# A change to a kernel

A Trainium2 kernel in raw Bass. Each change is traced through the code before it is run; then its result is given, and at the end why.

## The inputs

From the reference program:

~~~python
D_MODEL = 1024
BATCH = 1
SEQ = 256
DEPTH = 2
GRID_W = 64
CTX_LEN = 256
N_Q_HEADS = 8
N_KV_HEADS = 2
HEAD_DIM = 64
ATTN_WIDTH = N_Q_HEADS * HEAD_DIM
KV_WIDTH = N_KV_HEADS * HEAD_DIM
Q_BLOCK = 128
ROPE_THETA = 10000.0
POOL_WINDOWS = (2, 4, 8, 16)
N_POOL_GROUPS = 4
POOL_GROUP_DIM = 128
POOL_WIDTH = N_POOL_GROUPS * POOL_GROUP_DIM
MIX_IN_WIDTH = ATTN_WIDTH + 2 * KV_WIDTH + POOL_WIDTH
MIX_OUT_WIDTH = ATTN_WIDTH + POOL_WIDTH
CONV_WIDTH = D_MODEL
CONV_K = 3
N_EXPERTS = 16
EXPERT_FF = 1024
CAPACITY_FACTOR = 2
NORM_EPS = 1e-6
DEEPNORM_ALPHA = (2 * DEPTH) ** 0.25
DEEPNORM_BETA = (8 * DEPTH) ** -0.25
H_A = 8
NOPE = 64
ROPE_D = 32
V_A = 64
Q_LORA = 256
KV_LORA = 128
W_A = H_A * V_A
H_B = 8
HD_B = 64
W_B = H_B * HD_B
H_C = 8
HD_C = 64
W_C = H_C * HD_C
DECAY_LORA = 64
AAA_LORA = 64
MV_LORA = 32
SHIFT_COLS = 3 * W_C + DECAY_LORA + AAA_LORA
RWKV_DECAY_SCALE = 0.606531
GN_EPS = 64e-5
EPS = 1e-6
NEG_INF = -1e30
IN_COLS = sum(IN_SIZES)
def setup_inputs(seed=0):
    out = dict(first_inputs(seed))
    for name, value in second_inputs(seed + 1).items():
        if name != "x":
            out[name + "_2"] = value
    return out
def setup_inputs(seed=0):
    import zlib
    import numpy as np
    out = dict(_drawn_inputs(seed))
    spreads = {}
    factors = {'ctx': 8.0,
     'c_ctx': 3.175,
     'b_mod': 5.926,
     'q_norm_g': 8.0,
     'k_norm_g': 8.0,
     'pool_scale': 8.0,
     'mla_qa_g_2': 8.0,
     'mla_kva_g_2': 8.0,
     'mla_q_g_2': 8.0,
     'mla_knope_g_2': 8.0,
     'mla_krope_g_2': 8.0,
     'fox_q_g_2': 8.0,
     'fox_k_g_2': 8.0,
     'rwkv_k_k_2': 4.613,
     'rwkv_lnx_g_2': 6.202,
     'rwkv_lnx_b_2': 6.457}
    for name, (base, spread) in spreads.items():
        noise = np.random.default_rng([zlib.crc32(name.encode()), seed]).standard_normal(out[name].shape)
        drawn = base * np.exp(spread * noise) if base else spread * noise
        out[name] = __import__('jax').numpy.asarray(drawn.astype(out[name].dtype))
    for name, factor in factors.items():
        out[name] = (out[name] * factor).astype(out[name].dtype)
    return out
~~~

## The kernel

This version passes the check below. Parts that the changes do not touch are left out, as marked.

~~~python
from contextlib import ExitStack
import numpy as np
import concourse.bass as bass
from concourse import mybir
F32 = mybir.dt.float32
U32 = mybir.dt.uint32
ALU = mybir.AluOpType
ACT = mybir.ActivationFunctionType
AX_X = mybir.AxisListType.X
P = 128
T = 256
TT = T // P
D = 1024
KD = D // P
# ... lines 15 to 18 left out
HALF = 512
# ... lines 20 to 31 left out
LEVELS = 6
# ... lines 33 to 40 left out
BRANCHES = (2, 0, 1)
# ... lines 42 to 53 left out
    parts, at = [], {}
# ... lines 55 to 64 left out
    parts, at = [], {}
# ... lines 66 to 87 left out
    parts, at = [], {}
# ... lines 89 to 108 left out
    parts, at = [], {}
# ... lines 110 to 124 left out
    parts, at = [], {}
# ... lines 126 to 160 left out
    def up(self, *key):
        self.value += 1
        self.marks[key] = self.value
        return self.handle, 1
    def again(self, *key):
        return self.handle, 1
    def at(self, *key):
        return self.handle, self.marks.get(key, 1)
# ... lines 169 to 177 left out
MOD_GROUPS = {"front": [(0, j) for j in range(4)],
# ... lines 179 to 186 left out
MOD_BEHIND = (("early", 0, 1), ("early", 1, 2), ("late", 0, 2), ("late", 2, 4), ("late", 4, 6), ("late", 6, 6))
# ... lines 188 to 201 left out
    def modulation(group, first=0, end=None):
# ... lines 203 to 252 left out
def two_block_program(nc, w, out, cum_rows, marks, order):
# ... lines 254 to 259 left out
    for n, (key, _) in enumerate(order):
# ... lines 261 to 271 left out
        before = latest.get(place[n])
# ... lines 273 to 276 left out
    for key, shape in order:
# ... lines 278 to 284 left out
    with ExitStack() as ctx:
        def sb(name, cols, dt=F32):
            return ctx.enter_context(nc.sbuf_tensor(name, [P, cols], dt))
# ... lines 288 to 299 left out
        ps_t = ctx.enter_context(nc.psum_tensor("ps", [P, 8 * HALF], F32))
        def bank(b, n=HALF):
            return ps_t[:, b * HALF:b * HALF + n]
# ... lines 303 to 311 left out
        class Scratch:
            def __init__(self, at=0):
                self.top = at
            def take(self, cols, *dims):
                v = arena[:, self.top:self.top + cols]
                self.top += cols
                assert self.top <= ARENA, self.top
                if len(dims) == 1:
                    v = v.rearrange("p (a n) -> p a n", a=dims[0])
                if len(dims) == 2:
                    v = v.rearrange("p (a b n) -> p a b n", a=dims[0], b=dims[1])
                if len(dims) == 3:
                    v = v.rearrange("p (a b c n) -> p a b c n", a=dims[0], b=dims[1], c=dims[2])
                return v
        signals = {}
        def S(name):
            if name not in signals:
                handle = ctx.enter_context(nc.semaphore(name))
                signals[name] = Signal(handle, marks.setdefault(name, {}))
            return signals[name]
        landed = [ctx.enter_context(nc.semaphore(f"weights_landed{s}")) for s in range(WIDE + 2)]
        used = ctx.enter_context(nc.semaphore("weights_used"))
# ... lines 334 to 343 left out
        def slot(key, *dims):
            k, n = view[key] or (EG, D)
            return room(number[key], k * n).rearrange("p (k n) -> p k n", k=k)
        def has_landed(key):
            n = number[key]
            return landed[place[n]], arrived[n]
        def consumed(key):
            return used, number[key] + 1
# ... lines 352 to 359 left out
        m0.update(prob=sc.take(1024, 2), prob_t=sc.take(1024, 2), stat=sc.take(64))
# ... lines 361 to 363 left out
        m0.update(ut=sc.take(2048, KD), uc=sc.take(2048, KD))
        m0.update(sq=sc.take(512), sd=sc.take(512), xn=sc.take(512), t1=sc.take(512), t2=sc.take(512))
# ... lines 366 to 375 left out
        ff.update(wk=Scratch().take(256), chosen=Scratch(256).take(256), rank=Scratch(512).take(256), ut=Scratch(4096).take(2048, KD))
# ... lines 377 to 408 left out
        s2 = dict(ht=sc.take(2048, KD), oc=sc.take(1024, 4))
        low = sc.top
        s2.update(rkv=sc.take(3072, 3, 4), wal=sc.take(256))
        raw0 = sc.top
        s2.update(raw=sc.take(2 * 4 * 257, 2, 4), diff=sc.take(1024, 4), vd=sc.take(256), nu=sc.take(1024, 4))
        v_first = gate_t[:, 0:1024].rearrange("p (j t) -> p j t", j=4)
        merged = ln_t[:, :].rearrange("p (k t) -> p k t", k=KD)
# ... lines 416 to 419 left out
        for n in ("lw", "L", "a", "kk", "kmod", "eLm", "eN", "eH", "tmp"):
            rw[n] = sc.take(512)
        sg = Scratch(x0)
        rw.update(gb=sg.take(1024, 4, 2), gk=sg.take(1024, 4, 2))
        rw.update(eL=sc.take(512), kr=sc.take(1024, 2, 2, 2))
        b0 = sc.top
        rw.update(bt=sc.take(512, 2), kt=sc.take(512, 2), bh=sc.take(512, 2), kh=sc.take(512, 2), bonus=sc.take(512))
        rw.update(inv=sc.take(1024, 2, 2, 4))
        g0 = sc.top
        rw.update(prod=sc.take(512, 2, 4), lev0=sc.take(512, 4, 2), wk=sc.take(1024, 4, 2), v_tok=sc.take(512, 4, 2),
                  bh_tok=sc.take(512, 4, 2), kh_tok=sc.take(512, 4, 2), y=sc.take(512, 2), z=sc.take(512, 2),
                  odd=sc.take(256, 2, 2), even=sc.take(384, 3, 2), state=sc.take(256, 2, 2))
        rw["gh"] = Scratch(g0).take(1024, 4, 2)
        rw["lev1"] = Scratch(b0).take(512, 4, 2)
# ... lines 434 to 436 left out
        keep = Scratch(21760)
        oa, gates_kept = keep.take(1024, 4), keep.take(2048, KD)
        pairs = [(jj, tt) for tt in range(2) for jj in range(2)]
        sc = Scratch(low)
        at2 = dict(oa=oa, ob=gate_t[:, D:2 * D].rearrange("p (j t) -> p j t", j=4), cq=sc.take(512, 2), ckv=sc.take(256),
                   q=sc.take(2048, 8), k=sc.take(2048, 8), v=sc.take(1024, TT), fq=sc.take(1024, 4), fk=sc.take(1024, 4),
                   fv=sc.take(1024, TT))
        at2_sq = sc.top
        at2.update(sq=sc.take(1024, 2), sd=sc.take(1024, 2))
        ff_at = sc.top
        at2.update(xn=sc.take(512), t1=sc.take(512), t2=sc.take(512), score=sc.take(768, 2), prob=sc.take(768, 2),
                   prob_t=sc.take(768, 2), stat=sc.take(64))
        tk = dict(lat=at2["prob_t"].rearrange("p a n -> p (a n)").rearrange("p (a n) -> p a n", a=TT),
                  q=[at2[n].rearrange("p a n -> p (a n)").rearrange("p (h n) -> p h n", h=H2) for n in ("score", "prob")],
                  k=[x.rearrange("p (h n) -> p h n", h=H2) for x in (at2["prob_t"].rearrange("p a n -> p (a n)"), Scratch(ff_at).take(768))],
                  fq=[at2["sd"][:, a] for a in range(TT)], fk=[sc.take(512), Scratch(ff_at + 768).take(512)],
                  sq=at2["sq"].rearrange("p a n -> p (a n)"), ss=sc.take(64, 8), lat_ss=sc.take(8), gate=sc.take(48, 3),
                  t1=Scratch(at2_sq + 768).take(256, H2), t2=Scratch(ff_at + 1280).take(256, H2), rows=at2["cq"][0:16, 0, 0:P])
        at2["cum"] = Scratch(at2_sq).take(2048, TT * H2)
        at2["decay"] = Scratch(ff_at).take(1536, 2, 2)
        at2["mt"] = at2["t2"]
        merge_late = sc.take(3072, 12)
        assert sc.top <= 21760, sc.top
        late = at2["fk"].rearrange("p j t -> p (j t)")
# ... lines 461 to 466 stand in the diff
            if b == 2:
                return merge_late[:, 2 * i:2 * i + 2]
            if i >= 2:
                return merge_late[:, 4 + 2 * i:6 + 2 * i]
            return tab2[:, n_second + i * 2 * T:n_second + (i + 1) * 2 * T].rearrange("p (j t) -> p j t", j=2)
        def merge_done(l, b, i):
            if b == 0:
                return S("fill_act").at(l, 6 + i)
            if b == 1 and i < 2:
                return S("fill_act").at(l, 10 + i)
            return S("weave_act").at(l, 6 + i if b == 2 else 8 + i)
        def fill_jobs(l):
            jobs = [(("in", l, "gate_c"), i, s2["oc"][:, 2 * i:2 * i + 2]) for i in range(2)]
# ... lines 480 to 501 left out
        def made_in(name, a):
            if name == "q":
                o = 0 if a else 4 * HALF
                return ps_t[:, o:o + 768].rearrange("p (h n) -> p h n", h=H2)
# ... lines 506 to 521 left out
        def _(sp):
            n = 0
            while n < len(order):
                key, shape = order[n]
                if occupant[n] is not None:
                    sp.wait_ge(used, occupant[n] + 1)
                elif n >= widened:
                    sp.wait_ge(*consumed(("mix_in", 2)))
                    sp.wait_ge(*S("norm_dve").at("out", ("first", 2)))
                if key[0] == "expert":
                    _, layer, s = key
                    src = w["experts"][layer][s // (3 * KD), s % (3 * KD)]
                    if place[n] == HALVED:
                        sp.wait_ge(*S("post_pool").at("h", layer, 1))
                        for i, part in enumerate(halves_of(n)):
                            sp.dma_start(part, src[:, i * 2 * D:(i + 1) * 2 * D]).then_inc(landed[HALVED], 16)
                    else:
                        if place[n] == WHOLE:
                            sp.wait_ge(*S("post_act").at("centered", layer))
                        sp.dma_start(room(n, EG * D), src).then_inc(landed[place[n]], 16)
# ... lines 542 to 554 left out
            for a in range(TT):
                sp.wait_ge(*S("second_dve").at("residual", 1, a))
# ... lines 557 to 559 left out
        def _(act):
# ... lines 561 to 566 left out
            def mod_part(l, j):
                if (l, j) != mod_unit((l, j))[-1]:
                    return
                act.wait_ge(*consumed(("mod", l, j)))
                if mod_before((l, j), 2):
                    act.wait_ge(*S("mod_pe").at("fold", *mod_before((l, j), 2)))
                A(parts[mod_half((l, j))], bank(mod_bank((l, j))), ACT.Copy).then_inc(*S("mod_act").up("part", l, j))
            def turned(name, dst, a, scale, bias):
                act.wait_ge(*S("turn_pe").at(name, a, 0))
                for k in range(4):
                    src = bank(4 + 2 * a)[:, k * P:(k + 1) * P]
                    if bias is None:
                        A(dst[:, k, a * P:(a + 1) * P], src, ACT.Copy, scale=scale(k)).then_inc(*S("turn_act").up(name, a, k))
# ... lines 580 to 593 left out
            def pool_mean(g):
                act.wait_ge(*S("pool_pe").at("mean", g))
                A(m0["pooled"][:, g], bank(6 + g % 2, T), ACT.Copy).then_inc(*S("pool_act").up("mean", g))
            def attention0():
# ... lines 598 to 602 left out
                for w_ in range(10):
# ... lines 604 to 622 left out
                    if 1 <= w_ <= 8:
                        for hh in range(2):
# ... lines 625 to 628 left out
                            A(m0["prob_t"][:, hh], bank((6, 3)[hh]), ACT.Copy).then_inc(*Sa.up("prob_t", 0, v))
# ... lines 630 to 644 left out
            def router_norm(l):
# ... lines 646 to 653 left out
                for a, half in ((0, 0), (0, 1), (1, 0)):
                    act.wait_ge(*Sp.at("turned", l, a, half))
                    A(ff["ut"][:, 4 * half:4 * half + 4, a * P:(a + 1) * P], bank(4 + 2 * a + half).rearrange("p (k n) -> p k n", k=4),
                      ACT.Copy).then_inc(*S("route_act").up("ut", l, a, half))
                deviation(1)
            def ffn(l):
# ... lines 660 to 670 left out
                with act.Fori(0, NG) as g:
# ... lines 672 to 675 left out
                    act.wait_ge(used, g * (3 * KD) + (base + KD))
                    A(ff["hg"], ps_t[:, 0:2 * HALF], ACT.Silu).then_inc(*Sx.up("silu"))
# ... lines 678 to 682 left out
            def layer_norm(l, a):
# ... lines 684 to 686 left out
                act.wait_ge(*(S("second_dve").at("residual", l - 1, a) if l else S("post_dve").at("h", 1, 1, a)))
# ... lines 688 to 692 left out
            def layer_turn(l, a):
                turned(f"sec{l}", s2["ht"], a, lambda k: PC(f"norm_g{l}", k), None)
            def second(l):
                Sa, Sp, Sv = S("second_act"), S("second_pe"), S("second_dve")
                if l:
                    for a in range(TT):
                        layer_norm(l, a)
                        layer_turn(l, a)
                else:
                    layer_turn(l, 1)
                for n in range(4):
                    act.wait_ge(*consumed(("in", l, "rkv", n) if n < 3 else ("in", l, "lora")))
# ... lines 705 to 707 left out
                    if n < 3:
                        src = ps_t[:, 2 * n * HALF:(2 * n + 2) * HALF].rearrange("p (j t) -> p j t", j=4)
                        A(s2["raw"][:, n % 2, :, 1:257], src, ACT.Copy).then_inc(*Sa.up("raw", l, n))
                    else:
                        A(s2["raw"][:, 1, 0, 1:257], bank(6, T), ACT.Copy).then_inc(*Sa.up("raw", l, n))
                nc.scalar.preload_act_table_set("sigmoid_and_others")
                act.wait_ge(*Sv.at("mixed", l, 3))
                A(s2["wal"][0:64], s2["wal"][0:64], ACT.Tanh).then_inc(*Sa.up("tanh", l))
                if l:
                    act.wait_ge(*Sp.at("v_down"))
                    A(s2["vd"][0:32], bank(2, T)[0:32], ACT.Copy).then_inc(*Sa.up("v_down"))
                    for j in range(4):
                        act.wait_ge(*Sp.at("v_up"))
                        A(s2["nu"][:, j], bank(4 + j // 2)[:, j % 2 * T:j % 2 * T + T], ACT.Sigmoid, bias=PC("v0", j)
                          ).then_inc(*Sa.up("nu", j))
# ... lines 723 to 728 stand in the diff
                src = bank(fill_bank(n)).rearrange("p (j t) -> p j t", j=2)
                if key[2] == "merge":
                    A(dst, src, ACT.Tanh, scale=0.5).then_inc(*S("fill_act").up(l, n))
                else:
                    A(dst, src, ACT.Silu).then_inc(*S("fill_act").up(l, n))
            def recurrence(l, p):
                Sa, Sp, Sv, So = S("rwkv_act"), S("rwkv_pe"), S("rwkv_dve"), S("rwkv_pool")
                K = (l, p)
                def filled(point):
# ... lines 738 to 766 left out
                A(rw["ga"], bank(3)[:, T:2 * T].rearrange("p (r n) -> p r n", r=4), ACT.Copy).then_inc(*Sa.up("ga", *K))
                for i, (n, c) in enumerate((("v_tok", 0), ("bh_tok", 0), ("kh_tok", 0), ("wk", 64))):
                    act.wait_ge(*Sp.at("tok", *K, i))
                    A(rw[n][:, :, :, c:c + 64], bank(4 + i % 2).rearrange("p (r h c) -> p r h c", r=4, h=2), ACT.Copy
# ... lines 771 to 779 left out
                A(rw["wk"][:, :, :, 0:64], bank(4).rearrange("p (r h n) -> p r h n", r=4, h=2), ACT.Copy).then_inc(*Sa.up("w1", *K))
# ... lines 781 to 783 left out
                for c in range(2):
                    A(rw["y"].rearrange("p j (a c t) -> p c (j a) t", a=2, c=2)[:, c], bank(c, T).rearrange("p (r t) -> p r t", r=4),
                      ACT.Copy).then_inc(*Sa.up("y0", *K, c))
                act.wait_ge(*Sp.at("carried", *K, 0))
                A(rw["even"], bank(5, 384).rearrange("p (x j n) -> p x j n", x=3, j=2), ACT.Copy).then_inc(*Sa.up("even", *K))
                act.wait_ge(*Sp.at("carried", *K, 1))
                A(rw["odd"], bank(4, 256).rearrange("p (x j n) -> p x j n", x=2, j=2), ACT.Copy).then_inc(*Sa.up("odd", *K))
# ... lines 791 to 802 left out
            def attention_parts(l):
# ... lines 804 to 808 left out
                def latent(a):
                    act.wait_ge(*(consumed(("in", l, "latent")) if a else Tp.at("latent", l)))
# ... lines 811 to 815 left out
                def square(name, a):
# ... lines 817 to 823 left out
                    src = made_in(name, a)
                    A(squares_of(name, a).rearrange("p (h n) -> p h n", h=H2), src, ACT.Square).then_inc(*Ta.up("square", l, *u))
# ... lines 826 to 828 left out
                def evacuate(name, a):
                    act.wait_ge(*Tp.at("turned", l, name, a))
                    if name in "qk":
                        A(at2[name][0:96, 0:4, a * P:(a + 1) * P], bank(turned_in(name, a, 0))[0:96].rearrange("p (j t) -> p j t", j=4),
                          ACT.Copy, scale=PC(f"m{name}_g{l}", 0, 96)).then_inc(*Ta.up("out", l, name, a))
                    else:
                        A(at2[name][:, :, a * P:(a + 1) * P], bank(turned_in(name, a, 0)).rearrange("p (j t) -> p j t", j=4),
                          ACT.Copy, scale=PC(f"{name}_g{l}")).then_inc(*Ta.up("out", l, name, a))
# ... lines 837 to 851 left out
                for j in range(2):
                    A(at2["cq"][:, j], bank(2)[:, j * T:(j + 1) * T], ACT.Copy, scale=PC(f"qa_g{l}", j)).then_inc(*Ta.up("cq", l, j))
# ... lines 854 to 884 left out
            def weave_out(l, n):
                key, i, dst = weave_jobs(l)[n]
                act.wait_ge(*(consumed(key) if i else S("weave_pe").at(l, n)))
# ... lines 888 to 890 left out
                else:
                    A(dst, bank(fill_bank(n)), ACT.Copy).then_inc(*S("weave_act").up(l, n))
# ... lines 893 to 895 left out
            def attention2(l):
# ... lines 897 to 899 left out
                for w_ in range(9):
                    woven(l, POINTS + 2 * w_)
                    if w_ >= 1:
                        v = w_ - 1
                        for hh in range(2):
# ... lines 905 to 907 left out
                            A(at2["prob_t"][:, hh], bank(4 + hh, 384), ACT.Copy).then_inc(*Sa.up("prob_t", 1, l, v, hh))
# ... lines 909 to 939 left out
            for j in range(8):
                act.wait_ge(*consumed(("conv_in", 2 + j // 4)))
# ... lines 942 to 953 left out
        def _(pe):
# ... lines 955 to 1088 left out
            def attention0():
# ... lines 1090 to 1093 left out
                wg = small_t[:, 0:512].rearrange("p (g d) -> p g d", g=4)
# ... lines 1095 to 1193 left out
            def mixer1():
# ... lines 1195 to 1197 left out
                first = ("conv_in", 2)
# ... lines 1199 to 1207 left out
                for n, j in enumerate((2, 4, 3, 5, 0, 1)):
# ... lines 1209 to 1227 left out
                    group, first, end = MOD_BEHIND[n]
# ... lines 1229 to 1316 left out
            def second(l):
                Sa, Sp, Sv = S("second_act"), S("second_pe"), S("second_dve")
                ht = s2["ht"]
                first = ("in", l, "rkv", 0)
# ... lines 1321 to 1399 left out
            def recurrence(l, p, lora, ht, filler):
# ... lines 1401 to 1444 left out
                src = (lambda tt, jj: s2["rkv"][:, 2, 2 * p + jj, tt * P:(tt + 1) * P],
# ... lines 1446 to 1540 left out
                def chunk(c, x, carry):
                    tt, rows = c // 2, halves[c % 2]
                    for r, (jj, tt_) in enumerate(pairs):
                        if tt_ != tt:
                            continue
                        for hh in range(2):
                            o = (2 * x + jj) * 64
                            dst = bank(4 if c % 2 else 5)[halves[hh], o:o + 64]
# ... lines 1549 to 1560 left out
                def latent(a):
                    key = ("in", l, "latent")
                    if a == 0:
                        pe.wait_ge(*has_landed(key))
# ... lines 1565 to 1567 left out
                    if a:
                        mm.then_inc(used, 1)
# ... lines 1570 to 1604 left out
            def attention_parts(l):
# ... lines 1606 to 1635 left out
                pe.wait_ge(*has_landed(("ukv", l)))
                pe.wait_ge(*Tv.at("ckv", l))
                pe.wait_ge(*Ta.at("cq", l, 1))
# ... lines 1639 to 1641 left out
                pe.wait_ge(*has_landed(("uq", l)))
# ... lines 1643 to 1658 left out
                M(sums[:, 8:16], T2("until", second_at), tk["gate"][:, 2, 8:16], start=False, stop=True).then_inc(used, 1)
# ... lines 1660 to 1668 left out
                for a in range(TT):
                    mm = M(bank(2 + a), at2["ckv"][:, a * P:(a + 1) * P], wkv[:, :, 64:P], start=True, stop=True)
                    mm.then_inc(*((used, 1) if a else Sp.up("values", l)))
# ... lines 1672 to 1688 left out
                outs = (at2["oa"], at2["ob"], s2["oc"])
                for x, b in enumerate(BRANCHES):
                    key = ("proj", l, b)
                    pe.wait_ge(*has_landed(key))
                    pe.wait_ge(*(S("att_dve").at("value", 1, l, 7) if x else S("weave_act").at(l, 11)))
                    for i in range(KD):
                        if x == 2 and i % 2 == 0:
                            pe.wait_ge(*Sv.at("weighed", l, BRANCHES[0], i // 2))
                        mm = project(bank(4 * ((x + 1) % 2) + i // 2)[:, i % 2 * T:i % 2 * T + T],
                                     lambda k: slot(key)[:, k, i * P:(i + 1) * P], lambda k: outs[b][:, k], 4)
# ... lines 1699 to 1720 stand in the diff
                    n = (a + 1) * P
                    return M(bank(hh)[:, a * P:a * P + n], q[rows, j, a * P:(a + 1) * P], k[rows, j, 0:n], start=True, stop=True)
                for w_ in range(9):
                    if w_ < 8:
                        if w_:
                            pe.wait_ge(*Sv.at("score", 1, l, w_ - 1))
                        if w_ == 4:
                            pe.wait_ge(*S("tok_act").at("out", l, "fk", 1))
                        if w_ < 4:
# ... lines 1730 to 1778 left out
        def _(ve):
# ... lines 1780 to 1788 left out
            def mod_gate(l, j):
                if j % 6 == 4:
                    ve.wait_ge(*loaded(f"gate_bias{j // 6}", l + 1))
                ve.wait_ge(*(consumed(("mod", l, j)) if mod_place((l, j))[0] in MOD_KEPT else S("mod_pe").at("fold", l, j)))
                g = gate[:, j // 6, j % 2 * HALF:(j % 2 + 1) * HALF]
                V.tensor_tensor(g, bank(mod_row((l, j))), g, ALU.add).then_inc(*S("mod_dve").up("gate", l, j))
            def mod_sum(l, j):
                key = ("mod", l, j)
                part = parts[mod_half((l, j))]
                ve.wait_ge(*has_landed(key))
                before = mod_before((l, j), 2)
                ve.wait_ge(*(consumed(("mod",) + before) if mod_place(before)[0] in MOD_KEPT else S("mod_pe").at("fold", *before)))
                for k in range(KD):
# ... lines 1802 to 1806 left out
                    else:
                        V.tensor_scalar(part, slot(key)[:, k], scale, None, ALU.mult).then_inc(*S("mod_dve").up("sum", l, j, k))
            def mod_columns(l, group, *which):
                Sv = S("mod_dve")
                last = MOD_GROUPS[group][-1]
                ve.wait_ge(*(consumed(("mod",) + last) if group == "late" else S("mod_pe").at("fold", *last)))
# ... lines 1813 to 1818 left out
            def turned(name, dst, a, scale, bias):
                ve.wait_ge(*S("turn_pe").at(name, a, 1))
                for k in range(4, KD):
                    src = bank(5 + 2 * a)[:, k % 4 * P:k % 4 * P + P]
                    if bias is None:
                        V.tensor_scalar(dst[:, k, a * P:(a + 1) * P], src, scale(k), None, ALU.mult).then_inc(*S("turn_dve").up(name, a, k))
# ... lines 1825 to 1829 left out
            def norm(u, x, rows, n, gain, dst, bufs, rope=None, last_swap=None):
# ... lines 1831 to 1850 left out
                V.tensor_tensor(both(bufs["t1"][:, 0:m]), both(bufs["xn"][:, 0:m]), wide(rope[0]), ALU.mult
                                ).then_inc(*Sv.up("t1", u))
                ve.wait_ge(*Sp.at("swap", u))
                V.tensor_tensor(both(bufs["t2"][:, 0:m]), both(bank(7, m)), wide(rope[1]), ALU.mult
                                ).then_inc(*Sv.up("t2", u))
                ve.wait_ge(*Sv.at("t2", u))
                V.tensor_tensor(dst[0:rows, o:n], bufs["t1"][0:rows, 0:m], bufs["t2"][0:rows, 0:m], ALU.add
                                ).then_inc(*Sv.up("out", u))
            def mixer0():
# ... lines 1860 to 1862 left out
                for u in range(3):
                    if u == 2:
                        ve.wait_ge(*consumed(("mix_in", 1)))
# ... lines 1866 to 1870 left out
                ve.wait_ge(*consumed(("mix_in", 2)))
# ... lines 1872 to 2121 left out
            def layer_scale(l, a):
                ve.wait_ge(*S("second_act").at("root", l, a))
                V.tensor_scalar(xn_tok[:, a], h[:, a], at2["stat"][:, 44 + a:45 + a], None, ALU.mult
                                ).then_inc(*S("second_dve").up("normed", l, a))
            def layer_turn(l, a):
                turned(f"sec{l}", s2["ht"], a, lambda k: PC(f"norm_g{l}", k), None)
            def second(l):
# ... lines 2129 to 2135 left out
                for n in range(4):
# ... lines 2137 to 2143 left out
                    for j in range(tiles):
                        dst = s2["rkv"][:, n, j] if n < 3 else s2["wal"]
# ... lines 2146 to 2163 left out
            def recurrence(l, p):
# ... lines 2165 to 2169 left out
                def mul(dst, a, b, *key):
                    V.tensor_tensor(dst, a, b, ALU.mult).then_inc(*Sv.up(*key))
# ... lines 2172 to 2189 left out
                V.tensor_tensor(rw["eLm"], rw["L"], rw["lw"], ALU.subtract).then_inc(*Sv.up("before", *K))
                V.tensor_tensor(rw["eH"].rearrange("p (c t) -> p c t", c=8), chunks[:, :, CH - 1:CH].to_broadcast([P, 8, CH]), chunks,
                                ALU.subtract).then_inc(*Sv.up("exponents", *K))
# ... lines 2193 to 2235 left out
                for n in range(1, LEVELS):
                    for hh in range(2):
                        ve.wait_ge(*Sp.at("inv", *K, n, hh))
                        first, end = (1 - hh, 2 - hh) if n == LEVELS - 1 else (0, 2)
# ... lines 2240 to 2242 left out
                        V.tensor_tensor(m, m, change, ALU.subtract).then_inc(*Sv.up("inv", *K, n, hh))
# ... lines 2244 to 2287 left out
            def attention_parts(l):
# ... lines 2289 to 2316 left out
                def scale(name, a):
                    n = 96 if name == "q" else 64
                    ve.wait_ge(*Ta.at("root", l, name, a))
                    dst = tk[name][a][:, :, 0:n] if name in "qk" else made_in(name, a)
# ... lines 2321 to 2325 left out
                def rope(a):
                    x, t1, t2 = tk["q"][a], tk["t1"], tk["t2"]
                    over = lambda ap, n: ap.unsqueeze(1).to_broadcast([P, H2, n])
                    ve.wait_ge(*Tv.at("plain", l, "q", a))
                    V.tensor_tensor(t1, x[:, :, 64:96], over(straight(0, a), 32), ALU.mult).then_inc(*Tv.up("straight", l, a))
# ... lines 2331 to 2334 left out
                    V.tensor_tensor(x[:, :, 64:96], t1, t2, ALU.add).then_inc(*Tv.up("roped", l, a))
# ... lines 2336 to 2351 left out
                V.scalar_tensor_tensor(out=tk["gate"][:, 2], in0=tk["gate"][:, 0], scalar=0.0, in1=tk["gate"][:, 1], op0=ALU.min,
                                       op1=ALU.subtract).then_inc(*Tv.up("log_f", l))
# ... lines 2354 to 2365 left out
                ve.wait_ge(*consumed(("uq", l)))
# ... lines 2367 to 2374 left out
                for a in range(TT):
                    ve.wait_ge(*(consumed(("ukv", l)) if a else Sp.at("values", l)))
# ... lines 2377 to 2385 left out
                for x, b in enumerate(BRANCHES):
                    for i in range(4):
                        ve.wait_ge(*(Sp.at("proj", l, b, i) if i < 3 else consumed(("proj", l, b))))
                        ve.wait_ge(*merge_done(l, b, i))
                        m2 = merged[:, 2 * i:2 * i + 2].rearrange("p j t -> p (j t)")
                        dst = at2["mt"] if x else m2
                        if x and 4 * x + i >= 5:
                            y = 4 * x + i - 1
                            ve.wait_ge(*Sv.at("merged", l, BRANCHES[y // 4], y % 4))
                        V.scalar_tensor_tensor(out=dst, in0=merge_gate(b, i).rearrange("p j t -> p (j t)"), scalar=1.0,
                                               in1=bank(4 * ((x + 1) % 2) + i), op0=ALU.add, op1=ALU.mult).then_inc(*Sv.up("weighed", l, b, i))
# ... lines 2397 to 2410 stand in the diff
                K = (1, l)
                causal = T2("causal", second_at).unsqueeze(1).to_broadcast([P, 2, 384])
                for w_ in range(10):
                    if 1 <= w_ <= 8:
                        v = w_ - 1
                        c = 8 + 4 * (v % 2)
                        ve.wait_ge(*Sa.at("exp", *K, v, 1, 1))
                        V.reciprocal(st[:, 20:24], st[:, c:c + 4]).then_inc(*Sv.up("inverse", *K, v))
# ... lines 2419 to 2424 left out
                    if w_ < 8:
# ... lines 2426 to 2429 left out
                        V.scalar_tensor_tensor(out=at2["score"], in0=ps_t[:, 0:2 * HALF].rearrange("p (h n) -> p h n", h=2)[:, :, 0:384],
# ... lines 2431 to 2477 left out
        def _(po):
            G = nc.gpsimd
            def gate_bias(l, i):
                m = (2, 5)[i]
                if l:
                    po.wait_ge(*(S("post_dve").at("sum", 0, 1, 1, 1) if i else S("post_dve").at("weighed", 0, 0, 1, 1)))
                po.dma_start(gate[:, i], w["b_mod"][l:l + 1, m * D:(m + 1) * D].to_broadcast([P, D])
                             ).then_inc(loaded(f"gate_bias{i}")[0], 16)
            def ln_params(l, part, last):
                if last is not None:
                    po.wait_ge(*last)
                for i, n in enumerate(("ln_mix_g", "ln_mix_b") if part == 0 else ("ln_ffn_g", "ln_ffn_b")):
                    po.dma_start(ln[:, i], w[n][l:l + 1, :].to_broadcast([P, D])).then_inc(loaded("ln")[0], 16)
            def router_norm(l):
                So = S("post_pool")
                po.wait_ge(*loaded("ln", 4 * l + 2))
                po.wait_ge(*S("post_act").at("centered", l))
                G.tensor_tensor(h[:, 1], h[:, 1], ln[:, 0], ALU.mult).then_inc(*So.up("gained", l))
                po.wait_ge(*So.at("gained", l))
                G.tensor_tensor(h[:, 1], h[:, 1], ln[:, 1], ALU.add).then_inc(*So.up("h", l, 1))
            def router(l):
                if l:
                    po.wait_ge(*S("route_dve").at("w", 0, 1))
                po.dma_start(small_t[:, 512:640], w["w_router"][l]).then_inc(loaded("router")[0], 16)
            def lora_weights(l):
                for dst, src in ((small_t[:, 0:512], w["rwkv_lora"][l]),
                                 (small_t[:, 512:640], w["rwkv_v_down_2"]),
                                 (small_t[0:32, 640:1152], w["rwkv_v_up_2"][0])):
                    po.dma_start(dst, src).then_inc(loaded("small2")[0], 16)
            def decays(l):
                Sv, Sd = S("att_dve"), S("decay_pool")
                po.wait_ge(*S("tok_dve").at("rows", l))
                po.dma_start(cum_rows[l], tk["rows"]).then_inc(loaded("cum_rows")[0], 16)
                if l == 0:
                    lora_weights(1)
                po.wait_ge(*loaded("cum_rows", l + 1))
                po.wait_ge(*S("tok_dve").at("sum", l, "fk", 1))
                po.wait_ge(*S("tok_pe").at("turned", l, "fk", 1))
                po.dma_start(at2["cum"], cum_rows[l:l + 1].to_broadcast([P, TT * H2, P])).then_inc(loaded("cum")[0], 16)
                po.wait_ge(*loaded("cum", l + 1))
                cum = at2["cum"].rearrange("p (a h) n -> p h a n", a=TT)
                causal = T2("causal", second_at).unsqueeze(1).to_broadcast([P, 2, 384])
                for j in range(4):
                    if j >= 2:
                        po.wait_ge(*Sv.at("score", 1, l, 2 + j))
                    for hh in range(2):
                        for a, o, n in ((0, 0, P), (1, P, 2 * P)):
                            x = 24 + a * H2 + 2 * j + hh
                            G.tensor_scalar(at2["decay"][:, j % 2, hh, o:o + n].rearrange("p (a t) -> p a t", t=P),
                                            cum[:, 2 * j + hh, 0:a + 1], at2["stat"][:, x:x + 1], None, ALU.subtract
                                            ).then_inc(*Sd.up("part", l, j, hh, a))
                    po.wait_ge(*Sd.at("part", l, j, 1, 1))
                    G.tensor_tensor(at2["decay"][:, j % 2], at2["decay"][:, j % 2], causal, ALU.add).then_inc(*Sd.up("decay", l, j))
            def second(l):
                Sv, So = S("second_dve"), S("second_pool")
                if l == 0:
                    po.wait_ge(*consumed(("expert", 1, HALVED)))
                    po.dma_start(tab2[:, 0:n_second], w["tables_second"]).then_inc(loaded("tables_second")[0], 16)
                    po.wait_ge(*S("route_dve").at("w", 1, 1))
                    lora_weights(0)
                for p in range(2):
# ... lines 2539 to 2541 left out
                    po.wait_ge(*Ra.at("eH", *K))
                    po.wait_ge(*Rv.at("b", *K))
                    G.tensor_tensor(flat(rw["bh"]), rw["a"], rw["eH"], ALU.mult).then_inc(*Ro.up("hats", *K, 0))
                    G.tensor_tensor(flat(rw["kh"]), rw["kmod"], rw["eH"], ALU.mult).then_inc(*Ro.up("hats", *K, 1))
                    for n in range(1, LEVELS):
                        if n == 1:
                            po.wait_ge(*Rv.at("gb", *K))
                            po.wait_ge(*Rp.at("gram_k", *K))
                            po.wait_ge(*Ra.at("ga", *K))
                        if n >= 3:
                            po.wait_ge(*Rp.at("step", *K, n - 2, 1))
                        level = lambda name: T2(f"{name}{n}", second_at).unsqueeze(1).to_broadcast([P, 4, 64])
                        G.tensor_tensor(rw[f"lev{n % 2}"][:, :, 0], rw["gb"][:, :, 0, 0:64], level("level"), ALU.mult
                                        ).then_inc(*Ro.up("level", *K, n, 0))
                        G.tensor_tensor(rw[f"lev{n % 2}"][:, :, 1], rw["ga"], level("level_t"), ALU.mult
                                        ).then_inc(*Ro.up("level", *K, n))
                po.wait_ge(*S("rwkv_dve").at("o", l, 1))
                for x, name in enumerate(("q", "k")):
                    for c, (table, kind) in enumerate((("cos", "straight"), ("sin", "crossed"))):
                        G.tensor_tensor(tk["rope"][:, x, c], T2(table, second_at).rearrange("p (a n) -> p a n", a=TT),
# ... lines 2562 to 2567 stand in the diff
            po.wait_ge(*consumed(("mod", 0, 7)))
            ln_params(0, 0, S("pool_pe").at("out", 3))
            router(0)
            gate_bias(1, 0)
            router_norm(0)
            ln_params(0, 1, consumed(("expert", 0, HALVED)))
            gate_bias(1, 1)
            ln_params(1, 0, S("post_dve").at("h", 0, 1, 1))
            router(1)
            router_norm(1)
            ln_params(1, 1, consumed(("expert", 1, HALVED)))
            second(0)
            second(1)
def host_arrays(inp):
# ... lines 2582 to 2590 left out
    wide = dict(inp)
# ... lines 2592 to 2619 left out
~~~

## The check

Each version is built for the chip and then run in the instruction-level simulator with its race detector on. The run must end, and the outputs must be finite and agree with the reference within bounds. A version can fail by a data race, a semaphore race, a deadlock, NaN or inf, wrong values, a read of memory that it has not written, or a refusal by the build. The simulator fills memory that was never written with NaN and refuses most reads of bytes that still belong to an earlier tile.

## Change 1, to the kernel above

~~~diff
--- before.py
+++ after.py
@@ -461,6 +461,14 @@
         tk["rope"] = late[:, 0:256].rearrange("p (x c a n) -> p x c a n", x=2, c=2, a=TT)
         tk["kr"] = late[:, 256:320].rearrange("p (a n) -> p a n", a=TT)
         assert n_second + 1024 <= tab2.shape[1]
+        wg = dict(x=Scratch(6144).take(2048, 4),
+                  e=Scratch(at2_sq).take(512), u=Scratch(at2_sq + 512).take(512), w=Scratch(at2_sq + 1024).take(512))
+        wg["s"] = Scratch(8960).take(2048, 4, 4)
+        def blocks_of(l):
+            low, high = slot(("out", l, 0)), slot(("out", l, 1))
+            return low[:, 0:4], high[:, 0:4], low[:, 4:8], high[:, 4:8]
+        def quarter(i, j):
+            return merged[:, 4 * j:4 * j + 4, i * P:(i + 1) * P]
         def merge_gate(b, i):
             if b == 0:
                 return gates_kept[:, 2 * i:2 * i + 2]
@@ -723,6 +731,8 @@
                 for p in range(2):
                     recurrence(l, p)
                 attention_parts(l)
+                act.wait_ge(*S("quarter_pe").at("p1", l))
+                A(wg["e"], bank(0), ACT.Copy).then_inc(*S("quarter_act").up("e", l))
             def fill_out(l, n):
                 key, i, dst = fill_jobs(l)[n]
                 act.wait_ge(*(consumed(key) if i else S("fill_pe").at(l, n)))
@@ -1699,22 +1709,32 @@
                         if i % 2 and i < KD - 1:
                             mm.then_inc(*Sp.up("proj", l, b, i // 2))
                     mm.then_inc(used, 1)
+                last = BRANCHES[2]
+                Wp, Wv, Wa, Wo = S("quarter_pe"), S("quarter_dve"), S("quarter_act"), S("quarter_pool")
+                b11, b12, b21, b22 = blocks_of(l)
+                def quarters(b, lhs, rhs, first, stop):
+                    for k in range(4):
+                        mm = M(bank(b), lhs[:, k], rhs[:, k], start=first and k == 0, stop=stop and k == 3)
+                    return mm
                 for j in range(2):
                     pe.wait_ge(*has_landed(("out", l, j)))
-                last = BRANCHES[2]
-                for a in range(TT):
-                    for j in range(2):
-                        key = ("out", l, j)
-                        for k in range(KD):
-                            if a == 0 and j == 0 and k % 2 == 0:
-                                pe.wait_ge(*Sv.at("merged", l, last, k // 2))
-                            if a == 0 and k == 0:
-                                pe.wait_ge(*Sv.at("merged", l, last, j))
-                            mm = M(bank(2 * a + j), merged[:, k, a * P:(a + 1) * P], slot(key)[:, k], start=k == 0, stop=k == KD - 1)
-                        if a:
-                            mm.then_inc(used, 1)
-                        else:
-                            mm.then_inc(*Sp.up("out", l, j))
+                pe.wait_ge(*Sv.at("merged", l, last, 1))
+                quarters(0, quarter(0, 0), b11, True, True).then_inc(*Wp.up("p1", l))
+                pe.wait_ge(*Wv.at("s1", l))
+                pe.wait_ge(*Wo.at("t1", l))
+                quarters(2, wg["s"][:, 0], b12, True, True).then_inc(*Wp.up("p5", l))
+                pe.wait_ge(*Sv.at("merged", l, last, 3))
+                quarters(6, quarter(0, 1), b21, True, True).then_inc(*Wp.up("p2", l))
+                pe.wait_ge(*Wv.at("s2", l))
+                pe.wait_ge(*Wo.at("t2", l))
+                quarters(1, wg["s"][:, 1], wg["x"], True, True).then_inc(*Wp.up("p6", l))
+                pe.wait_ge(*Wv.at("s4", l))
+                quarters(4, wg["s"][:, 3], b22, True, True).then_inc(*Wp.up("p3", l))
+                pe.wait_ge(*Wv.at("s3", l))
+                pe.wait_ge(*Wo.at("t3", l))
+                quarters(3, wg["s"][:, 2], b11, True, True).then_inc(*Wp.up("p7", l))
+                pe.wait_ge(*Wo.at("t4", l))
+                quarters(7, quarter(1, 1), b21, True, True).then_inc(used, 2)
             def attention2(l, weaver):
                 Sa, Sp, Sv = S("att_act"), S("att_pe"), S("att_dve")
                 def score(hh, a, q, k, rows, j):
@@ -2397,14 +2417,49 @@
                         ve.wait_ge(*Sv.at("weighed", l, b, i))
                         if x:
                             V.tensor_tensor(m2, m2, at2["mt"], ALU.add).then_inc(*Sv.up("merged", l, b, i))
-                for a in range(TT):
-                    ve.wait_ge(*(consumed(("out", l, 1)) if a else Sp.at("out", l, 1)))
-                    V.scalar_tensor_tensor(out=h[:, a], in0=ps_t[:, 2 * a * HALF:(2 * a + 2) * HALF], scalar=0.5, in1=h[:, a],
-                                           op0=ALU.mult, op1=ALU.add).then_inc(*Sv.up("residual", l, a))
-                    if l == 0:
-                        layer_scale(1, a)
-                        if a == 0:
-                            layer_turn(1, 0)
+                Wp, Wv, Wa = S("quarter_pe"), S("quarter_dve"), S("quarter_act")
+                s1, s2_, s3, s4 = (wg["s"][:, i] for i in range(4))
+                e, u, w_ = wg["e"], wg["u"], wg["w"]
+                ve.wait_ge(*Sv.at("merged", l, BRANCHES[2], 3))
+                V.tensor_tensor(s1, quarter(1, 0), quarter(1, 1), ALU.add).then_inc(*Wv.up("s1", l))
+                V.tensor_tensor(s3, quarter(0, 0), quarter(1, 0), ALU.subtract).then_inc(*Wv.up("s3", l))
+                ve.wait_ge(*Wv.at("s1", l))
+                V.tensor_tensor(s2_, s1, quarter(0, 0), ALU.subtract).then_inc(*Wv.up("s2", l))
+                ve.wait_ge(*Wv.at("s2", l))
+                V.tensor_tensor(s4, quarter(0, 1), s2_, ALU.subtract).then_inc(*Wv.up("s4", l))
+                def onto(a, j, src, *key):
+                    dst = h[:, a, j * HALF:(j + 1) * HALF]
+                    return V.scalar_tensor_tensor(out=dst, in0=src, scalar=0.5, in1=dst, op0=ALU.mult, op1=ALU.add)
+                ve.wait_ge(*Wa.at("e", l))
+                onto(0, 0, e).then_inc(*Wv.up("h00", l))
+                ve.wait_ge(*Wp.at("p2", l))
+                ve.wait_ge(*Wv.at("h00", l))
+                onto(0, 0, bank(6)).then_inc(*Wv.up("h00b", l))
+                ve.wait_ge(*Wp.at("p6", l))
+                ve.wait_ge(*Wa.at("e", l))
+                V.tensor_tensor(u, e, bank(1), ALU.add).then_inc(*Wv.up("u", l))
+                ve.wait_ge(*Wv.at("u", l))
+                V.tensor_tensor(w_, u, bank(2), ALU.add).then_inc(*Wv.up("w", l))
+                ve.wait_ge(*Wv.at("w", l))
+                onto(0, 1, w_).then_inc(*Wv.up("h01", l))
+                ve.wait_ge(*Wp.at("p3", l))
+                ve.wait_ge(*Wv.at("h01", l))
+                onto(0, 1, bank(4)).then_inc(*Sv.up("residual", l, 0))
+                onto(1, 1, w_).then_inc(*Wv.up("h11", l))
+                onto(1, 0, u).then_inc(*Wv.up("h10", l))
+                if l == 0:
+                    layer_scale(1, 0)
+                ve.wait_ge(*Wp.at("p7", l))
+                ve.wait_ge(*Wv.at("h10", l))
+                onto(1, 1, bank(3)).then_inc(*Wv.up("h11b", l))
+                onto(1, 0, bank(3)).then_inc(*Wv.up("h10b", l))
+                if l == 0:
+                    layer_turn(1, 0)
+                ve.wait_ge(*consumed(("out", l, 1)))
+                ve.wait_ge(*Wv.at("h10b", l))
+                onto(1, 0, bank(7)).then_inc(*Sv.up("residual", l, 1))
+                if l == 0:
+                    layer_scale(1, 1)
             def attention2(l):
                 Sa, Sp, Sv = S("att_act"), S("att_pe"), S("att_dve")
                 st = at2["stat"]
@@ -2562,6 +2617,18 @@
                                         T2(f"{name}_{kind}{l}", second_at).unsqueeze(1).to_broadcast([P, TT, 32]), ALU.mult
                                         ).then_inc(*S("rope_pool").up("rope", l, x, c))
                 decays(l)
+                Wp, Wo = S("quarter_pe"), S("quarter_pool")
+                b11, b12, b21, b22 = blocks_of(l)
+                for j in range(2):
+                    po.wait_ge(*has_landed(("out", l, j)))
+                G.tensor_tensor(b12, b12, b11, ALU.subtract).then_inc(*Wo.up("t1", l))
+                po.wait_ge(*Wo.at("t1", l))
+                G.tensor_tensor(wg["x"], b22, b12, ALU.subtract).then_inc(*Wo.up("t2", l))
+                po.wait_ge(*Wo.at("t2", l))
+                po.wait_ge(*Wp.at("p1", l))
+                G.tensor_tensor(b11, wg["x"], b11, ALU.subtract).then_inc(*Wo.up("t3", l))
+                po.wait_ge(*Wp.at("p2", l))
+                G.tensor_tensor(b21, b21, wg["x"], ALU.subtract).then_inc(*Wo.up("t4", l))
             po.wait_ge(*consumed(("mod", 0, 3)))
             gate_bias(0, 0)
             gate_bias(0, 1)
~~~

### Trace

1. The hunks, in order.
- Allocation: `wg` holds x at arena 6144 (2048 columns), e/u/w at `at2_sq` (512 each) and s at 8960 (2048). `blocks_of` views the two out slots as four blocks; `quarter` views `merged`.
- ACT: after `attention_parts(l)`, wait p1, then copy bank 0 to e.
- PE: the 32 output matmuls become seven groups of four, in banks 0, 2, 6, 1, 4, 3, 7. The last does `then_inc(used, 2)`.
- DVE: s1 to s4, u, w and ten `onto` additions into `h`, with the layer norm pieces moved among them.
- Pool: after `decays(l)`, t1 to t4, three of them in place in the weight slots.
- Semaphores: quarter_pe, quarter_dve, quarter_act and quarter_pool, each incremented by one engine only.

2. Algebra. t1 gives B12−B11. t2 gives x = B22−B12+B11. t3 gives x−B11 = B22−B12. t4 gives B21−x. On the left, S1=A21+A22, S2=S1−A11, S3=A11−A21, S4=A12−S2.
- C11 = P1+P2: banks 0 (through e) and 6.
- u = P1+S2·x; w = u+S1·T1. C12 = w+S4·B22: bank 4.
- C22 = w+S3·T3: bank 3. C21 = u+P7+A22·(B21−x): banks 3 and 7.
These are the Winograd identities with T4's sign reversed and added, so they hold. Each addition keeps the old factor 0.5.

3. Shapes. `quarter(i,j)` is [P,4,128]; a slot block is [P,4,512]; each matmul writes 512 fp32, one bank. `low[:,4:8]` is valid because the old loop used `slot(key)[:, k]` for k up to 7. Pool touches SBUF only. Each DVE instruction has at most one PSUM input, which the Trainium skill's PSUM page requires. All operands start at partition 0.

4. Weight blocks. Does Pool overwrite a block still being read? t3 writes b11 after `Wp.at("p1")`, and its own earlier read in t1 was waited for. t4 writes b21 after p2. p5 waits t1, p6 waits t2, p7 waits t3 and the last group waits t4. b22 is never written. All six block accesses have an ordering wait.

5. Slot release. `used` rises by 2 only on the final matmul. PE has waited t3 and t4 by then, so a DMA passing `occupant[n] + 1` follows all Pool accesses too. The old code raised the two counts separately in the same order, so the total is unchanged. Is an increment of 2 legal? The Trainium skill's overview says compute semaphores increment by 1. Whether the builder enforces that is not shown; it remains an H risk.

6. Where does x lie? From `low`, the sizes 512+256+2048+2048+1024+1024+1024+1024 put `at2_sq` at low+8960. Adding 2048, 1536, 2304, 64, 512, 120 and 3072 puts sc.top at low+18616. The assertion gives low ≤ 3144, and ht plus oc already give low ≥ 3072. With low=3072, k is 5888–7936, v is 7936–8960, fq and fk are 8960–11008, and sq starts at 12032. So x covers most of k and 256 columns of v; s covers fq and fk. A 72-column shift changes no neighbour that matters.

7. By the waits in `decays` alone, Pool could write x while attention2 runs. Are k and v dead? `decays` ends with j=3, whose wait is `Sv.at("score", 1, l, 5)`. The wait for fk at `w_ == 4` makes trips 0–3 the k trips. PE loops over range(9) with scores for w_<8, while ACT turns v=w_−1; the value product for v=3 therefore likely falls no later than PE trip 4. DVE's score 5 follows PE's score 5, and the Trainium skill's TensorE page says matmuls finish in program order. So reads of k and of MLA's v precede x's write. The value lines are left out, but the trip counts suggest their place.

8. s and e/u/w. s1 follows `merged` index 3, hence all fox scores, so fq and fk are dead. e follows p1, after decays have used `cum`. `merge_gate` reads gates_kept, merge_late and tab2, none overlapping. mt is at2's t2, above sd. In layer 1, wal and raw cover x, but their producers follow PE's final matmul.

9. PSUM. The last projection (x=2) uses banks 4–7 and x=1 uses 0–3. p1 waits `merged` 1 of the last branch, which follows DVE's reading of banks 0–3. p2 waits `merged` 3, which frees banks 4–7. `quarter(0,0)` needs k 0–3, which is i=0,1; `quarter(0,1)` needs i=2,3. Bank 0 is read only by ACT and then left alone. No two engines meet in a bank.

10. DVE ordering. Is h00b complete at `residual` 0? DVE later waits u, w and h01 on the same cumulative semaphore, so yes. h11b precedes h10b, which is waited before `residual` 1. Bank 3 is read twice, both after p7. u and w are read after their waits.

11. Next layer. `layer_scale(1, 0)` writes xn_tok while the last group may still read `merged`; formerly it also ran while a=1 matmuls read `merged`, so no alias arises there. sec1 transposes for a=0 use banks 4 and 5, after normed 0, which follows bank 4's read. For a=1, banks 6 and 7 follow normed 1. Rkv into banks 2 and 3 needs ht; DVE's turn for a=0 is issued after both bank 3 reads on a strict FIFO queue.

12. Could ACT's layer_norm(1,0) overwrite u or w? It may start after `residual` 0, while `onto(1, 1, w_)` and `onto(1, 0, u)` are still to run. Its destination is in left-out lines; no printed line puts it at sq. This stays an unproved B risk.

13. Cycles. ACT waits p1 only after its attention work. PE needs t1 and s1, neither needing more than `merged` and landed weights. Pool's t3 and t4 need p1 and p2, which PE issues before the groups waiting on them. DVE's turn 0 needs PE's transposes, which follow the final group; that group needs only t4. DVE itself waits for the final group afterwards. No cycle.

14. Weighing. Nothing printed fails. The riskiest access is x over k and v, closed by the wait on score 5. Left over are the increment of 2 and the hidden destination of layer_norm. The forecast is a pass.

Verdict before the run: it passes the check (chance of passing: 77 in 100).

### Result

The version passed the check. It also gave the right result on a Trainium2 chip.

## Why change 1 passed

A near version failed with a data race:

~~~text
PsumBankConflict: PSUM bank conflict (core 0): DVE READ(ps) and the earlier Activation READ(ps) both use PSUM bank 0, partitions 0-31, and nothing orders them: the earlier instruction is Activation instruction #366 and engine DVE is only synchronized with Activation instructions through #365.
Prior Instruction I-1338 : ACT Activation wait:S[quarter_pe]>=1 out=[dt.float32@arena_set+7936:[[24832, 128], [1, 512]]] in=[dt.float32@ps_set:[[4096, 128], [1, 512]], 0, 1, 0] func=ActivationFunctionType.Copy  update:S[quarter_act]++1
[cut]
~~~

From that version to this one:

~~~diff
--- before.py
+++ after.py
@@ -462,7 +462,7 @@
         tk["kr"] = late[:, 256:320].rearrange("p (a n) -> p a n", a=TT)
         assert n_second + 1024 <= tab2.shape[1]
-        by_k = lambda name: at2[name].rearrange("p h n -> p (h n)")
-        wg = dict(x=by_k("k").rearrange("p (k n) -> p k n", k=4), s=by_k("q").rearrange("p (i k n) -> p i k n", i=4, k=4),
-                  e=at2["v"][:, 0], u=at2["v"][:, 1], w=at2["cq"].rearrange("p a n -> p (a n)"))
+        wg = dict(x=Scratch(6144).take(2048, 4),
+                  e=Scratch(at2_sq).take(512), u=Scratch(at2_sq + 512).take(512), w=Scratch(at2_sq + 1024).take(512))
+        wg["s"] = Scratch(8960).take(2048, 4, 4)
         def blocks_of(l):
             low, high = slot(("out", l, 0)), slot(("out", l, 1))
@@ -1735,5 +1735,5 @@
                 quarters(3, wg["s"][:, 2], b11, True, True).then_inc(*Wp.up("p7", l))
                 pe.wait_ge(*Wo.at("t4", l))
-                quarters(5, quarter(1, 1), b21, True, True).then_inc(used, 2)
+                quarters(7, quarter(1, 1), b21, True, True).then_inc(used, 2)
             def attention2(l, weaver):
                 Sa, Sp, Sv = S("att_act"), S("att_pe"), S("att_dve")
@@ -2431,6 +2431,6 @@
                     dst = h[:, a, j * HALF:(j + 1) * HALF]
                     return V.scalar_tensor_tensor(out=dst, in0=src, scalar=0.5, in1=dst, op0=ALU.mult, op1=ALU.add)
-                ve.wait_ge(*Wp.at("p1", l))
-                onto(0, 0, bank(0)).then_inc(*Wv.up("h00", l))
+                ve.wait_ge(*Wa.at("e", l))
+                onto(0, 0, e).then_inc(*Wv.up("h00", l))
                 ve.wait_ge(*Wp.at("p2", l))
                 ve.wait_ge(*Wv.at("h00", l))
@@ -2458,5 +2458,5 @@
                 ve.wait_ge(*consumed(("out", l, 1)))
                 ve.wait_ge(*Wv.at("h10b", l))
-                onto(1, 0, bank(5)).then_inc(*Sv.up("residual", l, 1))
+                onto(1, 0, bank(7)).then_inc(*Sv.up("residual", l, 1))
                 if l == 0:
                     layer_scale(1, 1)
~~~

The most fragile place is PSUM bank 0. PE signals `p1`, and ACT then runs `A(wg["e"], bank(0), ACT.Copy)`. DVE needs the same product for the first quarter of `h`. In the near version DVE waited only `Wp.at("p1", l)` and ran `onto(0, 0, bank(0))`. That wait puts both readers after PE but says nothing between them. The message names this pair: a DVE read and the Activation read of bank 0, with Activation #366 unordered because DVE was synchronized only through #365. The printed I-1338 is that copy, waiting `S[quarter_pe]>=1` and updating `quarter_act`.

The passing version waits `Wa.at("e", l)` and runs `onto(0, 0, e)`. ACT is then the only reader of this product in bank 0, and its semaphore orders the SBUF copy before DVE reads it.

The deciding rule is in the message and on the Trainium skill's PSUM page: two engines on one bank and quadrant collide, reads against reads included, so two readers of one bank need an order. The page measured ScalarE-read with VectorE-read raising the error on trn2; no chip run of the near version is shown. The passing version gave the right result on a chip.

The trace in hindsight. The forecast was right. Step 9 decided it: "Bank 0 is read only by ACT and then left alone" is exactly what the near version lacked, though step 14 named x over k and v as the riskiest access instead.

Step 1 is false in "ten `onto` additions": the diff has nine (h00, h00b, h01, bank 4, h11, h10, h11b, h10b, bank 7).

Step 6's assumed low=3072 puts v at 7936, and the message confirms it: the near version's e was `at2["v"][:, 0]`, printed at arena_set+7936.

The run settles step 5's doubt: `then_inc(used, 2)` builds and works here. It also shows no race for step 12's layer_norm, whose destination is left out. Step 7 rested partly on left-out value lines.

To carry over. When a change copies a PSUM product out on one engine and also uses it on another, check whether both read the bank after the same producer wait. That wait does not order the two readers, whereas reading the copy behind the copier's semaphore does.
